# A change to a kernel

A Trainium2 kernel in Tile. Each change is traced through the code before it is run; then its result is given, and at the end why.

## The inputs

From the reference program:

~~~python
D_MODEL = 1024
BATCH = 1
SEQ = 256
DEPTH = 2
N_MEM = 256
MLSTM_HEADS = 4
MLSTM_HEAD_DIM = D_MODEL // 16
MLSTM_WIDTH = MLSTM_HEADS * MLSTM_HEAD_DIM
MLSTM_CHUNK = 64
MLSTM_CONV = 4
CONF_CHANNELS = D_MODEL // 4
CONF_KERNEL = 31
FOX_HEADS = 8
FOX_HEAD_DIM = D_MODEL // 16
FOX_WIDTH = FOX_HEADS * FOX_HEAD_DIM
FOX_BLOCK = 128
MIX_WIDTH = MLSTM_WIDTH + CONF_CHANNELS + FOX_WIDTH
XATTN_HEADS = 4
XATTN_HEAD_DIM = D_MODEL // 8
XATTN_WIDTH = XATTN_HEADS * XATTN_HEAD_DIM
D_FF = ((8 * D_MODEL // 3) + 255) // 256 * 256
N_EXPERTS = 8
TOP_K = 2
EXPERT_FF = D_FF
N_DENSE_LAYERS = (DEPTH + 1) // 2
N_MOE_LAYERS = DEPTH // 2
EPS = 1e-6
IN_SPLITS = (2 * MLSTM_WIDTH, MLSTM_WIDTH, MLSTM_WIDTH, MLSTM_HEADS, MLSTM_HEADS,
             2 * CONF_CHANNELS, FOX_WIDTH, FOX_WIDTH, FOX_WIDTH, FOX_HEADS)
IN_WIDTH = sum(IN_SPLITS)
IN_SPLIT_IDX = tuple(int(i) for i in np.cumsum(IN_SPLITS)[:-1])
kernel_name = "hybrid_mlstm_conformer_fox_moe_block"
~~~

The reference program's inputs, by name, type and shape:

~~~text
x: float32 [1, 256, 1024]
mem: float32 [1, 256, 1024]
norm_mix_w: float32 [2, 1024]
w_in: float32 [2, 1024, 3088]
mlstm_conv_w: float32 [2, 4, 512]
mlstm_conv_b: float32 [2, 512]
mlstm_b_i: float32 [2, 4]
mlstm_b_f: float32 [2, 4]
mlstm_norm_w: float32 [2, 256]
conf_conv_w: float32 [2, 31, 256]
conf_conv_b: float32 [2, 256]
conf_ln_w: float32 [2, 256]
conf_ln_b: float32 [2, 256]
fox_b_f: float32 [2, 8]
w_out: float32 [2, 1024, 1024]
norm_xattn_w: float32 [2, 1024]
norm_mem_w: float32 [2, 1024]
xattn_w_q: float32 [2, 1024, 512]
xattn_w_kv: float32 [2, 1024, 1024]
xattn_w_o: float32 [2, 512, 1024]
norm_ffn_w: float32 [2, 1024]
ffn_w_gate: float32 [1, 1024, 2816]
ffn_w_up: float32 [1, 1024, 2816]
ffn_w_down: float32 [1, 2816, 1024]
router_w: float32 [1, 1024, 8]
moe_w_gate: float32 [1, 8, 1024, 2816]
moe_w_up: float32 [1, 8, 1024, 2816]
moe_w_down: float32 [1, 8, 2816, 1024]
norm_final_w: float32 [1024]
~~~

## The kernel

This version passes the check below. Parts that the changes do not touch are left out, as marked.

~~~python
from contextlib import ExitStack, nullcontext
from itertools import chain, cycle, islice, repeat
import concourse.bass as bass
import concourse.tile as tile
from concourse import mybir
F32 = mybir.dt.float32
F32R = mybir.dt.float32r
BF16 = mybir.dt.bfloat16
I32 = mybir.dt.int32
AF = mybir.ActivationFunctionType
ALU = mybir.AluOpType
AX = mybir.AxisListType
PSUM = bass.MemoryType.PSUM
P = 128
T = 256
NT = T // P
D = 1024
KD = D // P
DEPTH = 2
FF = 2816
NFC = FF // 256
E = 8
EPS = 1e-6
NEG = -1e30
MAGIC = 1597463007.0
NSP = 132
NORMS = {"mix": 90, "xattn": 98, "mem": 106, "ffn": 114}
WOUT = (2, 3, 1, 0)
SEQ = ("ffmffcmf", "mcmmmcm")
# ... lines 30 to 36 stand in the diff
C = 64
NSHORT = 4
PLACES = (None, 0, 4, 1, 5, 2, 6, 3)
GROUPS = ((0,), (1, 2), (3, 4), (5, 6), (7,))
KEEP = 20
def run(gen):
    for _ in gen:
        pass
def order(pattern, **gens):
    for c in pattern:
        yield from islice(gens[c], 1)
class Norm:
    pass
class Halves:
    def __init__(self, *tiles):
        self.tiles = tiles
    def __getitem__(self, at):
        p, s = at
        h = s.start // 1024
        return self.tiles[h][p, s.start - h * 1024:s.stop - h * 1024]
class Trunk:
    def __init__(self, ctx, tc, a, out):
# ... lines 59 to 66 left out
    def weight_order(self):
        a, o = self.a, []
        rows = lambda w, j: w[j * 256:(j + 1) * 256, :].rearrange("(k p) n -> p k n", p=P)
        xk = lambda l, j: (("xk", l, j), a["xk"][l, j])
        for l in range(DEPTH):
# ... lines 72 to 80 left out
            o += [(("out", l, j), rows(a["w_out"][l], j)) for j in WOUT]
# ... lines 82 to 85 left out
            o += [(("xo", l, j), rows(a["xattn_w_o"][l], j)) for j in range(2)]
            if l == 0:
                o += [xk(l + 1, 0)]
            if l % 2 == 0:
                m = l // 2
                gu = [(("gu", l, fc, k), a["ffn_gu"][m, fc, k]) for fc in range(NFC) for k in range(2)]
                dn = [(("dn", l, fc), rows(a["ffn_w_down"][m], fc)) for fc in range(NFC)]
            else:
                m = l // 2
                gu = [(("gu", l, q * NFC + fc, k), self.expert_gu(m, q, fc, k))
                      for q in range(E) for fc in range(NFC) for k in range(2)]
                dn = [(("dn", l, q * NFC + fc), self.expert_dn(m, q, fc)) for q in range(E) for fc in range(NFC)]
# ... lines 98 to 106 left out
    def expert_gu(self, m, q, fc, hf):
        gu = self.a["moe_gu"]
        if q == 0:
            return gu[m, E - 1, fc, hf]
        return lambda: gu[m, bass.ds(self.ids[PLACES[q]], 1), fc, hf].rearrange("o p n -> p (o n)")
    def expert_dn(self, m, q, fc):
        dn = self.a["moe_w_down"]
        if q == 0:
            return dn[m, E - 1, fc * 256:(fc + 1) * 256, :].rearrange("(k p) n -> p k n", p=P)
        return lambda: dn[m, bass.ds(self.ids[PLACES[q]], 1), fc * 256:(fc + 1) * 256, :].rearrange(
            "o (k p) n -> p (o k) n", p=P)
    def load(self, src):
        src = src() if callable(src) else src
        slot = self.free.pop(0)
        st = slot()
        dst = st.rearrange("p (a b) -> p a b", b=src.shape[2]) if len(src.shape) == 3 else st
        self.fetched = self.nc.sync.dma_start(dst, src)
        return slot, st
    def halves(self, name):
        return Halves(*[next(self.pools[name]).tile([P, 1024], F32R, name=name) for _ in range(2)])
    def halve(self, slot, st):
# ... lines 128 to 136 left out
        self.free.append(slot)
        return wh, wl
    def spare(self):
        tile = self.big("wsp", F32, (P, 2048))
        self.free.append(lambda: tile)
        return self.free[-1]
    def stage(self):
        while self.free and self.nload < len(self.order):
            if self.free[0] is self.kept and self.nload >= len(self.order) - KEEP:
                self.free.pop(0)
# ... lines 147 to 160 left out
    def post(self, n, where, step):
        self.due.setdefault((self.now + n, where), []).append(step)
# ... lines 163 to 166 left out
    def high(self, i, q):
# ... lines 168 to 172 left out
        _, st, wh, _ = self.parts[i]
        s = slice(q * 1024, (q + 1) * 1024)
        self.nc.scalar.activation(wh[:, s], st[:, s], AF.Copy)
    def low(self, i, q):
        if i not in self.parts:
            return
        slot, st, wh, wl = self.parts[i]
# ... lines 180 to 182 left out
        if q == 1:
# ... lines 184 to 186 left out
            self.free.append(slot)
            self.stage()
    def slot(self, key, *products):
        t = self.nused
        assert self.order[t][0] == key, (self.order[t][0], key)
        self.now += 1
        if t + 1 < len(self.order) and t + 1 >= self.nsplit and t + 1 not in self.parts:
            self.high(t + 1, 0)
            self.high(t + 1, 1)
        self.places("act")
        self.high(t + 2, 0)
        self.low(t + 1, 0)
        self.places("dve mid", "act mid")
        self.high(t + 2, 1)
        self.low(t + 1, 1)
        w = self.ready.pop(key)
        products[0](*w)
        self.places("pe mid")
        products[1](*w)
        self.places("pe")
        self.nused += 1
    def rest(self):
        self.now += 1
        self.places("act", "dve mid", "act mid", "pe mid", "pe")
    def build(self):
# ... lines 212 to 220 stand in the diff
        self.sm = pool("sm", 4)
        self.t8 = pool("t8", 6)
        self.nr = pool("nr", 2)
        self.prm = const.tile([P, DEPTH, NSP], F32, name="prm")
        nc.sync.dma_start(self.prm, a["prm"].rearrange("l p n -> p l n"))
        x = self.x = const.tile([P, NT, D], F32, name="x")
        for i in range(NT):
            nc.sync.dma_start(x[:, i, :], a["x"][0, i * P:(i + 1) * P, :])
        self.onesb = const.tile([P, P], BF16, name="onesb")
        nc.gpsimd.memset(self.onesb, 1.0)
        self.warm(WARM[0])
        with tc.tile_pool(name="mid", bufs=1) as self.md, tc.tile_pool(name="wkb", bufs=2) as self.wb:
            with tc.tile_pool(name="tmp", bufs=1) as tmp:
                ii = tmp.tile([P, P], I32, name="ii")
                nc.gpsimd.iota(ii, pattern=[[1, P]], base=0, channel_multiplier=-1)
                jf = tmp.tile([P, P], F32, name="jf")
                nc.vector.tensor_copy(jf, ii)
                self.ident = const.tile([P, P], F32, name="ident")
                nc.vector.tensor_scalar(self.ident, jf, 0.0, None, op0=ALU.is_equal)
                self.identb = self.md.tile([P, P], BF16, name="identb")
                nc.vector.tensor_copy(self.identb, self.ident)
# ... lines 242 to 266 left out
                nc.gpsimd.iota(ei, pattern=[[1, E], [-1, E]], base=0, channel_multiplier=0)
                ef = tmp.tile([P, E, E], F32, name="ef")
                nc.vector.tensor_copy(ef, ei)
                self.before = const.tile([P, E, E], F32, name="before")
                nc.vector.tensor_scalar(self.before, ef, 0.0, None, op0=ALU.is_gt)
            self.norm = self.begin("mix", 0)
            blocks = [(i, b) for i in range(NT) for b in range(2)]
            with tc.manual_schedule(engines={mybir.EngineType.Activation, mybir.EngineType.DVE}):
                square = lambda i, b: self.square(x[:, i, b * 512:(b + 1) * 512], self.norm.ss[:, i, b:b + 1])
                for q in blocks[:2]:
                    square(*q)
                for i, b in blocks:
                    self.turn(self.norm, x[:, i, :], i, b)
                self.warm(WARM[1])
                self.ahead(1)
                for q in blocks[2:]:
                    square(*q)
                self.diagonals(self.norm)
                self.ahead(2)
            for l in range(DEPTH):
                self.mixer(l)
                self.xattn(l)
# ... lines 289 to 296 stand in the diff
            self.xg = [self.big("xg", shape=(P, 2 * KD * P)) for _ in range(2)]
            self.spare()
            self.kept = self.spare()
            self.moe(0, 1)
    def warm(self, n):
        if n:
            ps = self.psum(name="wm")
            for _ in range(n):
                self.nc.tensor.matmul(ps[:, 0:P], self.onesb, self.onesb, start=True, stop=True)
    def paced(self):
        return self.tc.issue_after(self.mark.ins) if self.mark is not None else nullcontext()
    def urgent(self):
        return self.tc.high_priority(URGENT)
    def weave(self, main, fill, gap):
        main, fill = iter(main), iter(fill)
        while True:
            with self.urgent():
                if next(main, None) is None:
                    return
            t = 0.0
            while t < gap:
                c = next(fill, None)
                if c is None:
                    break
                t += c
    def psum(self, shape=(P, 512), name="ps"):
        return self.ps.tile(list(shape), F32, name=name, tag="ps")
    def big(self, name, dt=F32R, shape=(P, KD, T)):
        return self.t8.tile(list(shape), dt, name=name, tag="t8")
    def m4(self, name, shape):
        return self.md.tile(list(shape), F32, name=name, tag="m4", bufs=5)
    def m2(self, name, shape, dt=F32):
        return self.md.tile(list(shape), dt, name=name, tag="m2", bufs=6)
    def b2(self, name, shape, dt=F32):
        return self.wb.tile(list(shape), dt, name=name, tag="b2", bufs=6)
    def b1(self, name, shape, dt=F32):
        return self.wb.tile(list(shape), dt, name=name, tag="b1", bufs=6)
# ... lines 334 to 340 left out
    def split(self, hi, lo, src, scale=None):
        self.split_hi(hi, src, scale)
        self.split_lo(hi, lo, src, scale)
    def split_hi(self, hi, src, scale=1.0):
        return self.nc.scalar.activation(hi, src, AF.Copy, scale=1.0 if scale is None else scale)
    def split_lo(self, hi, lo, src, scale=None):
        if scale is None:
            self.nc.vector.tensor_tensor(lo, src, hi.bitcast(F32), op=ALU.subtract)
        else:
            self.nc.vector.scalar_tensor_tensor(lo, src, scale, hi.bitcast(F32), op0=ALU.mult, op1=ALU.subtract)
    def rsqrt(self, v, n, y=None):
        nc, sm = self.nc, self.sm
        if y is None:
# ... lines 354 to 358 left out
        for _ in range(3):
# ... lines 360 to 363 left out
    def square(self, src, ss):
        junk = self.nr.tile([P, 512], BF16, name="junk", bufs=1)
        self.nc.scalar.activation(junk, src, AF.Square, scale=1.0 / 32, accum_out=ss)
    def begin(self, name, l):
# ... lines 368 to 370 left out
        n.h = [self.big(f"hT{s}") for s in "hl"]
        n.ss = self.nr.tile([P, NT, 2], F32, name="ss")
        n.col = n.row = n.dg = None
        n.keep = self.md if name == "mem" else self.nr
        n.todo = []
        return n
    def turn(self, n, src, i, b):
        nc = self.nc
        ps = self.psum((P, 4, P), "hnt")
# ... lines 380 to 382 left out
        for k, o in enumerate(parts):
            self.turned = self.split_hi(n.h[0][o], ps[:, k, :], n.w[:, o[1]:o[1] + 1])
        for k, o in enumerate(parts):
            self.split_lo(n.h[0][o], n.h[1][o], ps[:, k, :], n.w[:, o[1]:o[1] + 1])
    def columns(self, n, col=None):
        if n.col is None:
            v = self.nr.tile([P, NT], F32, name="ssv")
            self.nc.vector.scalar_tensor_tensor(v, n.ss[:, :, 0], EPS, n.ss[:, :, 1], op0=ALU.add, op1=ALU.add)
            n.col = self.rsqrt(v, NT, n.keep.tile([P, NT], F32, name="ncol") if col is None else col)
        return n.col
    def diagonals(self, n):
        n.dg = [self.nr.tile([P, P], F32, name="ndg") for _ in range(NT)]
# ... lines 395 to 397 left out
    def rows(self, n):
        if n.row is None:
            ps = self.psum(name="nrow")
            n.row = n.keep.tile([P, T], F32, name="nrow")
            for i, dg in enumerate(n.dg or self.diagonals(n)):
                self.nc.tensor.matmul(ps[:, i * P:(i + 1) * P], self.ones, dg, start=True, stop=True)
            self.nc.scalar.activation(n.row, ps[:, 0:T], AF.Copy)
        return n.row
    def both(self, n):
        return self.rows(n)[:, None, :].to_broadcast([P, 2, T])
# ... lines 408 to 435 left out
    def scaled(self, n, dst, j, sc=None):
        def post(ps):
            o = dst[:, 2 * j:2 * j + 2, :]
            if sc is None:
                self.mark = self.nc.vector.tensor_tensor(o, ps, self.both(n), op=ALU.mult)
            else:
                self.mark = self.nc.vector.scalar_tensor_tensor(o, ps, sc, self.both(n), op0=ALU.mult, op1=ALU.mult)
        return post
# ... lines 444 to 447 left out
    def fm(self, key, hT, post):
        wh, wl = self.w(*key)
        ps = self.psum((P, 2, T), "fm")
# ... lines 451 to 457 left out
        post(ps)
    def tm(self, keys, hT, post):
        ps = [self.psum(name="tm") for _ in range(NT)]
        for hf in range(2):
            wh, wl = self.w(*keys[hf])
            for i in range(NT):
# ... lines 464 to 470 left out
                if hf == 1:
                    post(i, ps[i])
    def project(self, keys, chunks, cT, last, norm):
        ps = [[self.psum(name="pr") for _ in range(2)] for _ in range(NT)]
# ... lines 475 to 487 left out
        for j in range(nk - last):
# ... lines 489 to 491 left out
        ws = [self.w(*keys[j]) for j in range(nk - last, nk)]
        for i in range(NT):
            for j in range(nk - last, nk):
                yield from part(i, j, ws[j - nk + last])
    def residual(self, i, n, ps, norm):
        xs = self.x[:, i, n * 512:(n + 1) * 512]
        with self.urgent():
            self.nc.vector.tensor_tensor(xs, xs, ps, op=ALU.add)
        self.square(xs, norm.ss[:, i, n:n + 1])
        norm.todo.append(lambda: self.turn(norm, self.x[:, i, :], i, n))
    def gate_weights(self, l):
        gw = self.m2("gwp", (P, KD, 64))
        self.nc.sync.dma_start(gw, self.a["w_gate"][l])
        g = [self.m2(f"gw{s}", (P, KD, 64), F32R) for s in "hl"]
        with self.tc.issue_after(self.halved.ins):
            self.split_hi(g[0], gw)
        self.split_lo(g[0], g[1], gw)
        return g, self.prm[0:12, l, 122:124]
    def gate_rows(self, psg, gb):
        nc, md = self.nc, self.md
        zg = md.tile([64, T], F32, name="zg")
        nc.vector.tensor_tensor(zg, psg[0:64, 0:T], self.rows(self.norm)[0:64, :], op=ALU.mult)
# ... lines 514 to 519 left out
        nc.scalar.activation(self.sm.tile([1, 1], F32, name="tab", bufs=1), lf[0:1, 0:1], AF.Exp)
# ... lines 521 to 539 left out
    def gate_cols(self):
# ... lines 541 to 543 left out
        ps = self.psum(name="gc")
# ... lines 545 to 549 left out
    def attend(self, heads, scores, values, lead):
# ... lines 551 to 573 left out
        def turn(h):
            pe, n = st[h]
            pt = self.psum(name="pt")
# ... lines 577 to 592 left out
    def fox(self, cat, fq, fk, fv):
        nc = self.nc
        po, made = {}, {}
        def scores(h):
            if h % 2 == 0:
                pair(h)
            return made.pop(h), ((0, 128), (128, 384)), 1.0
        def pair(h):
            ps = [self.psum(name="fs") for _ in range(2)]
# ... lines 602 to 615 left out
            made[h], made[h + 1] = ps
        def values(h, pT):
            if h % 2 == 0:
                po[h // 2] = self.psum(name="po")
            o = po[h // 2][(h % 2) * 64:(h % 2) * 64 + 64, 0:256]
# ... lines 621 to 623 left out
            if h % 2:
                c = 4 + h // 2
                self.split(cat[0][:, c, :], cat[1][:, c, :], po.pop(h // 2)[:, 0:256])
# ... lines 627 to 639 left out
    def conf_norm(self, cat, hc, lw, lb):
        nc, sm = self.nc, self.sm
        pm = self.psum(name="lm")
# ... lines 643 to 649 left out
        pc = self.psum(name="lv")
# ... lines 651 to 657 left out
        dg = [self.b1("dg", (P, P)) for _ in range(NT)]
# ... lines 659 to 661 left out
        pr = self.psum(name="lr")
# ... lines 663 to 672 left out
    def mlstm(self, cat, qk, v1, so, nw):
        nc, sm = self.nc, self.sm
        psh = [self.psum(name="mh") for _ in range(NT)]
        pv = [p[:, 0:260].rearrange("p (h d) -> p h d", d=65) for p in psh]
        sws = {}
        for h in range(5):
            if h < 4:
                pw = self.psum(name="mw")
# ... lines 681 to 687 left out
                if h % 2 == 0:
                    made = [self.psum(name="ms") for _ in range(2)]
                    for s in range(NT):
                        for k in range(2):
                            r = slice(k * 64, k * 64 + 64)
                            o = made[k][:, 0:256] if s == 0 else made[k][:, 256:384]
                            nc.tensor.matmul(o, qk[r, 2 + h // 2, s * P:(s + 1) * P], qk[r, h // 2, s * P:T],
                                             start=True, stop=True)
                ps = made[h % 2]
# ... lines 697 to 725 left out
        for i in range(NT):
            ps = self.psum(name="mt")
# ... lines 728 to 730 left out
            for c, o in enumerate(parts):
                self.split_hi(cat[0][o], ps[:, c * P:(c + 1) * P], nw[:, c:c + 1])
            for c, o in enumerate(parts):
                self.split_lo(cat[0][o], cat[1][o], ps[:, c * P:(c + 1) * P], nw[:, c:c + 1])
        yield 1.0
    def mixer(self, l):
# ... lines 737 to 749 left out
        cat = [self.big(f"cat{s}") for s in "hl"]
# ... lines 751 to 753 left out
        def glu(j):
            def post(ps):
                ag = self.b2("ag", (P, 2, T))
                nc.vector.tensor_tensor(ag, ps, self.both(norm), op=ALU.mult)
                sg = self.b1("sg", (P, T))
                nc.scalar.activation(sg, ag[:, 1, :], AF.Tanh, scale=0.5)
                nc.vector.scalar_tensor_tensor(u[:, j, 30:], sg, 1.0, ag[:, 0, :], op0=ALU.add, op1=ALU.mult)
            return post
        def conv(j):
            def post(ps):
                for b in range(2):
                    c = 2 * j + b
                    pad = self.b1("pad", (P, 3 + T))
                    nc.gpsimd.memset(pad[:, 0:3], 0.0)
                    nc.vector.tensor_tensor(pad[:, 3:], ps[:, b, :], self.rows(norm), op=ALU.mult)
                    cv = self.b1("cv", (P, T))
                    nc.vector.tensor_scalar(cv, pad[:, 3:], mw[:, c, 3:4], mb[:, c:c + 1], op0=ALU.mult, op1=ALU.add)
                    for t in range(3):
                        nc.vector.scalar_tensor_tensor(cv, pad[:, t:t + T], mw[:, c, t:t + 1], cv,
                                                       op0=ALU.mult, op1=ALU.add)
                    th = self.b1("th", (P, T))
                    nc.scalar.activation(th, cv, AF.Tanh, scale=0.5)
                    nc.vector.scalar_tensor_tensor(qk[:, c, :], th, 1.0, cv, op0=ALU.add, op1=ALU.mult)
            return post
# ... lines 778 to 794 left out
        psg = self.psum(name="gates")
# ... lines 796 to 821 left out
        mid = self.xk(l, 0) if l == 0 else iter(())
        run(taps)
        norm = self.conf_norm(cat, hc, lw, lb)
        self.weave(order(SEQ[0], f=attn, m=heads, c=norm), mid, 0.8)
        run(mid)
        self.weave(order(SEQ[1], c=norm, m=heads), islice(wout, 16), 0.8)
        run(wout)
    def xattn(self, l):
# ... lines 830 to 839 left out
        ox = [self.big(f"ox{s}", shape=(P, 4, T)) for s in "hl"]
        def scores(h):
            ps = self.psum(name="xs")
# ... lines 843 to 846 left out
        def values(h, pT):
            po = self.psum(name="xo")
            v = pT.rearrange("p (i m t) -> p m i t", i=2, m=2)
            for m in range(2):
                nc.tensor.matmul(po[:, 0:T], vx[:, m, h * P:(h + 1) * P], v[:, m], start=m == 0, stop=m == 1)
            self.split(ox[0][:, h, :], ox[1][:, h, :], po[:, 0:T])
# ... lines 853 to 855 left out
        if l == DEPTH - 1:
            self.o = self.spare()().rearrange("p (i d) -> p i d", i=NT)
            self.spare()
# ... lines 859 to 867 left out
    def dense(self, j, l):
# ... lines 869 to 876 left out
        ps = [[self.psum(name="fd") for _ in range(2)] for _ in range(NT)]
        def down(fc, hh, hl):
            wh, wl = self.w("dn", l, fc)
            for i in range(NT):
                ts = slice(i * P, (i + 1) * P)
                for n in range(2):
                    for k in range(2):
                        fs = slice(k * 1024 + n * 512, k * 1024 + (n + 1) * 512)
                        self.mm3(ps[i][n], hh[:, k, ts], hl[:, k, ts], wh[:, fs], wl[:, fs],
                                 fc == 0 and k == 0, fc == NFC - 1 and k == 1)
                    if fc == NFC - 1:
# ... lines 888 to 890 left out
        for fc in range(NFC):
            hid = [self.b2(f"hid{s}", (P, 2, T), F32R) for s in "hl"]
            for k in range(2):
                def post(gu):
                    g = self.m2("g", (P, 2, T))
                    nc.vector.tensor_tensor(g, gu, self.both(norm), op=ALU.mult)
                    s = self.b1("fs", (P, T))
                    nc.scalar.activation(s, g[:, 0, :], AF.Silu)
                    nc.vector.tensor_tensor(s, s, g[:, 1, :], op=ALU.mult)
                    self.split(hid[0][:, k, :], hid[1][:, k, :], s)
                run(self.fm(("gu", l, fc, k), hT, post))
                if k == 0 and todo:
                    down(*todo.pop(0))
            todo.append((fc, *hid))
# ... lines 905 to 911 left out
    def route(self, hT, fill):
        nc, md = self.nc, self.md
        pl = self.psum((P, NT, 2, E), name="rt")
# ... lines 915 to 923 left out
        g1, g2 = [self.wb.tile([P, 256], F32, name="es")[:, 0:NT * E * E].rearrange("p (i e f) -> p i e f", i=NT, e=E)
                  for _ in range(2)]
# ... lines 926 to 937 left out
        pp = self.psum(name="rt")
# ... lines 939 to 947 left out
    def sort(self, pos, gates, pp):
# ... lines 949 to 952 left out
        space = lambda n: self.wb.tile([P, 256], F32, name="es")[:, 0:n * F * F]
# ... lines 954 to 984 left out
        nc.vector.scalar_tensor_tensor(mx, num[:, 1, NSHORT - 1:NSHORT], float(P - C), num[:, 1, F - 1:F],
                                       op0=ALU.add, op1=ALU.max)
        nc.vector.tensor_tensor(mx, mx, cnt[:, E - 1:E], op=ALU.max)
        mxi = md.tile([P, 1], I32, name="mxi")
        nc.vector.tensor_copy(mxi, mx)
        self.ids = [nc.values_load(ids[0:1, r:r + 1], engines=[mybir.EngineType.SP], min_val=0, max_val=F - 1)
                    for r in range(F)]
        return *out, cap, mxi
    def moe(self, j, l):
        tc, nc, a, md, wb, sm = self.tc, self.nc, self.a, self.md, self.wb, self.sm
        hm = [md.tile([P, NT, D], F32R, name=f"hm{s}") for s in "hl"]
        norm = self.norm
        twice = md.tile([P, 2, C], BF16, name="twice")
        eye = md.tile([P, C], F32, name="eye")
        xs = md.tile([P, 2 * KD * C], F32R, name="xs")
        def halves(i, n):
            s = slice(n * 512, (n + 1) * 512)
            self.split(hm[0][:, i, s], hm[1][:, i, s], self.x[:, i, s])
        with tc.manual_schedule(engines={mybir.EngineType.DVE}), self.urgent():
            self.flush(norm)
            halves(0, 0)
# ... lines 1006 to 1011 stand in the diff
        def gather(lists, xg):
            oh = lists[0][0]
            lo = C if lists[0][1] else 0
            w = len(lists) * P - lo
            ohs = oh.rearrange("p i n s -> p i (n s)")
            xg = [t.rearrange("p (k s t) -> p k s t", s=2, t=C) if short else t.rearrange("p (s k t) -> p k s t", s=2, t=P)
                  for t, (_, short) in zip(xg, lists)]
            xr = wb.tile([P, len(lists)], F32, name=f"xr{len(lists)}")
            at = [slice(m * P + (C if short else 0), (m + 1) * P) for m, (_, short) in enumerate(lists)]
            ps = {}
            def products(k):
                ps[k] = self.psum(name="xg")
                for s in range(2):
                    for i in range(NT):
                        nc.tensor.matmul(ps[k][:, lo:lo + w], hm[1 - s][:, i, k * P:(k + 1) * P], ohs[:, i, lo:lo + w],
                                         start=s == 0 and i == 0, stop=s == 1 and i == NT - 1)
            def highs(k):
                for t, c in zip(xg, at):
                    self.split_hi(t[:, k, 0], ps[k][:, c], norm.w[:, k:k + 1])
            def lows(k):
                for t, c in zip(xg, at):
                    self.split_lo(t[:, k, 0], t[:, k, 1], ps[k][:, c], norm.w[:, k:k + 1])
            def scales():
                ps["r"] = self.psum(name="xr")
                for m in range(len(lists)):
                    for i in range(NT):
                        nc.tensor.matmul(ps["r"][:, m:m + 1], oh[:, i, m, :].bitcast(F32), rms[:, i:i + 1],
# ... lines 1039 to 1041 left out
            def steps():
                for k in range(KD):
                    products(k)
# ... lines 1045 to 1049 left out
            def spread(n):
                for k in range(KD):
                    self.post(n + k, "pe", lambda k=k: products(k))
                    self.post(n + k + 1, "act mid", lambda k=k: highs(k))
                    self.post(n + k + 2, "dve mid", lambda k=k: lows(k))
                self.post(n + KD, "pe", scales)
                self.post(n + KD + 1, "dve mid", keep_scales)
            return xg, xr, steps, spread
        turns, downs, adds = [], [], []
        def behind():
            for q in (turns, downs, adds):
                if q:
                    q.pop(0)()
        def drain():
            while turns or downs or adds:
                behind()
        def later(step):
            downs.append(step)
            if len(downs) == 1:
                downs.insert(0, lambda: None)
        def evacuate(ps, oh, gate):
            y = []
            po = self.psum(name="eo")
            for i in range(NT):
                nc.tensor.transpose(po[:, i * P:(i + 1) * P], oh[:, i, :].bitcast(F32), self.ident)
            oT = wb.tile([P, T], F32R, name="oT", bufs=1)
            nc.vector.tensor_copy(oT, po[:, 0:T])
            for n in range(2):
                yh = wb.tile([P, 512], F32R, name="yh")
                yl = wb.tile([P, 512], F32R, name="yl")
                self.split(yh, yl, ps[n])
                y.append((yh, yl))
            adds.append(lambda: None)
            for i in range(NT):
                adds.append(lambda i=i: scatter(i, oT, y, gate))
        def scatter(i, oT, y, gate):
            ts = slice(i * P, (i + 1) * P)
            for n in range(2):
                pz = self.psum(name="ez")
                nc.tensor.matmul(pz, oT[:, ts], y[n][1], start=True, stop=False)
                nc.tensor.matmul(pz, oT[:, ts], y[n][0], start=False, stop=True)
                xs = self.x[:, i, n * 512:(n + 1) * 512]
                nc.vector.scalar_tensor_tensor(xs, pz, gate(i), xs, op0=ALU.mult, op1=ALU.add)
        def expert(gu, dn, x, xr, oh, gate):
            ps = [self.psum(name="ed") for _ in range(2)]
            def turn(fc, s):
                pt = self.psum((P, 2, P), "et")
                for k in range(2):
                    nc.tensor.transpose(pt[:, k, :], s[:, k * P:(k + 1) * P], self.ident)
                hh = wb.tile([P, 2, P], F32R, name="ehh", bufs=3)
                hl = wb.tile([P, 2, P], F32R, name="ehl", bufs=3)
                self.split(hh, hl, pt)
                later(lambda: down(fc, hh, hl))
            def down(fc, hh, hl):
                wh, wl = dn(fc)
                for n in range(2):
                    for k in range(2):
                        fs = slice(k * 1024 + n * 512, k * 1024 + (n + 1) * 512)
                        self.mm3(ps[n], hh[:, k, :], hl[:, k, :], wh[:, fs], wl[:, fs],
                                 fc == 0 and k == 0, fc == NFC - 1 and k == 1)
                if fc == NFC - 1:
                    evacuate(ps, oh, gate)
            for fc in range(NFC):
                pg = self.psum(name="eg")
                for hf in range(2):
                    wh, wl = gu(fc, hf)
                    for k in range(4):
                        c = hf * 4 + k
                        fs = slice(k * 512, (k + 1) * 512)
                        self.mm3(pg, x[:, c, 0], x[:, c, 1], wh[:, fs], wl[:, fs], c == 0, c == KD - 1)
                s = wb.tile([P, 256], F32, name="es")
                nc.scalar.activation(s, pg[:, 0:256], AF.Silu, scale=xr)
# ... lines 1122 to 1128 stand in the diff
                fs = slice(k * 512, (k + 1) * 512)
                self.mm3(pg, x[:, c, 0], x[:, c, 1], wh[:, fs], wl[:, fs], c == 0, c == KD - 1)
            def chain(pg):
                s = wb.tile([P, 256], F32, name="es")
                h = [wb.tile([P, 2, P], F32R, name=f"eh{p}", bufs=3) for p in "hl"]
                pt = self.psum((P, 2, P), "et")
                def turn():
                    for k in range(2):
                        nc.tensor.transpose(pt[:, k, :], s[:, k * P:(k + 1) * P], self.ident)
                self.post(1, "act", lambda: nc.scalar.activation(s, pg[:, 0:256], AF.Silu, scale=xr))
                self.post(1, "dve mid", lambda: nc.vector.scalar_tensor_tensor(
                    s, pg[:, 256:512], xr, s, op0=ALU.mult, op1=ALU.mult))
                self.post(1, "pe", turn)
                self.post(2, "act", lambda: self.split_hi(h[0], pt))
                self.post(2, "dve mid", lambda: self.split_lo(*h, pt))
                return h
            def down(ps, h, n, k, start, stop, wh, wl):
                fs = slice(k * 1024 + n * 512, k * 1024 + (n + 1) * 512)
                self.mm3(ps[n], h[0][:, k, :], h[1][:, k, :], wh[:, fs], wl[:, fs], start, stop)
            return part, chain, down
        def short(x, xr):
            both = x.rearrange("p k s t -> p k (s t)")
            comb = wb.tile([P, C], F32, name="comb")
            nc.vector.tensor_scalar(comb, eye, xr, None, op0=ALU.mult)
            def part(pg, hf, k, wh, wl):
                c = hf * 4 + k
                fs = slice(k * 512, (k + 1) * 512)
                for w in (wl, wh):
                    nc.tensor.matmul(pg, both[:, c], w[:, fs], start=c == 0 and w is wl, stop=c == KD - 1 and w is wh)
            def chain(pg):
                g = wb.tile([P, 512], F32, name="eg", bufs=1)
                s = wb.tile([P, 256], F32, name="es")[:, 0:2 * C].rearrange("p (k t) -> p k t", t=C)
                h = wb.tile([P, 2, P], F32R, name="ehh", bufs=3)
                hs = h.rearrange("p k (s t) -> p k s t", t=C)
                pt = self.psum((P, 4, C), "et")
                def turn():
                    for b in range(4):
                        nc.tensor.matmul(pt[:, b, :], g[:, b * P:(b + 1) * P], comb, start=True, stop=True)
                self.post(1, "act", lambda: nc.scalar.activation(g, pg, AF.Copy))
                self.post(1, "pe mid", turn)
                self.post(2, "act", lambda: nc.scalar.activation(s, pt[:, 0:2, :], AF.Silu))
                self.post(2, "dve mid", lambda: nc.vector.tensor_tensor(s, s, pt[:, 2:4, :], op=ALU.mult))
                self.post(2, "act mid", lambda: self.split_hi(hs[:, :, 0, :], s))
                self.post(3, "dve mid", lambda: self.split_lo(hs[:, :, 0, :], hs[:, :, 1, :], s))
                return h
            def down(ps, h, n, k, start, stop, wh, wl):
                fs = slice(k * 1024 + n * 512, k * 1024 + (n + 1) * 512)
# ... lines 1176 to 1207 stand in the diff
                    self.slot(("gu", l, q * NFC + fc, hf), *[
                        lambda wh, wl, k=k: [part(pg, hf, j, wh, wl) for j in (k, k + 1)] for k in (0, 2)])
                h = chain(pg)
                def downs(fc=fc, h=h):
                    steps = [lambda wh, wl, n=n: [
                        down(ps, h, n, k, fc == 0 and k == 0, fc == NFC - 1 and k == 1, wh, wl) for k in range(2)]
# ... lines 1214 to 1221 stand in the diff
        groups = {}
        def lists_of(n):
            places = GROUPS[n]
            oh = wb.tile([P, NT, len(places), P], F32R, name="oh")
            which = [(oh, q % 2 == 1) for q in places]
            def mark(i, m, q):
                p = pos[:, i, E - 1:E] if q == 0 else by[0][:, i, PLACES[q]:PLACES[q] + 1]
                src = twice.rearrange("p s t -> p (s t)") if which[m][1] else self.slots
                return nc.vector.tensor_scalar(oh[:, i, m, :], src, p, None, op0=ALU.is_equal)
            marks = [lambda i=i, m=m, q=q: mark(i, m, q) for i in range(NT) for m, q in enumerate(places)]
            xg, xr, steps, spread = gather(which, [self.xg[q // 2 % 2] if q % 2 == 0 else xs for q in places])
            groups[n] = oh, xg, xr
            return marks, steps, spread
        def prepare():
            marks, steps, _ = lists_of(0)
            for m in marks:
                self.hold = m()
            return steps()
        def spread(n):
            marks, _, rest = lists_of(n)
            for i, m in enumerate(marks):
                self.post(1 + i, "dve mid", m)
            rest(1 + len(marks))
# ... lines 1245 to 1250 left out
        gates = md.tile([P, NT, E], F32, name="gates")
        nc.vector.tensor_tensor(nm, nm, rms, op=ALU.mult)
        for i in range(NT):
            nc.scalar.activation(gates[:, i, :], lg[:, i, :], AF.Exp, bias=nm[:, i:i + 1], scale=rms[:, i:i + 1])
        nc.vector.tensor_tensor(gates, gates, sel, op=ALU.mult)
        su = md.tile([P, NT], F32, name="esum")
        nc.vector.tensor_reduce(su, gates, axis=AX.X, op=ALU.add)
        nc.vector.reciprocal(su, su)
        nc.vector.tensor_tensor(gates, gates, su[:, :, None].to_broadcast([P, NT, E]), op=ALU.mult)
        *by, cap, mxi = self.sort(pos, gates, pp)
        nc.vector.tensor_copy(twice, self.slots[:, None, 0:C].to_broadcast([P, 2, C]))
        nc.vector.tensor_tensor(eye, self.ident[:, 0:C], self.ident[:, C:P], op=ALU.add)
        longest = nc.values_load(mxi[0:1, 0:1], min_val=0, max_val=T + P - C)
        with tc.manual_schedule(engines={mybir.EngineType.PE, mybir.EngineType.Activation, mybir.EngineType.DVE}):
            for n, places in enumerate(GROUPS):
                oh, xg, xr = groups.pop(n)
                for m, q in enumerate(places):
                    def at(fc):
                        if q == E - 1 and fc == NFC - 6:
                            self.final_weights()
                        if m == len(places) - 1 and fc == 2 and n + 1 < len(GROUPS):
# ... lines 1272 to 1281 stand in the diff
        cnt = md.tile([P, 1], F32, name="no")
        nc.vector.memset(cnt, 1.0)
        fetch = lambda src: self.halve(*self.load(src))
        gus, dns = a["moe_gu"], a["moe_w_down"]
        with tc.If(longest > P):
            with tc.For_i(0, E, 1) as ev:
                pick = sm.tile([P, E], F32, name="pick", bufs=1)
                nc.vector.tensor_scalar(pick, self.slots[:, 0:E], cnt[:, 0:1], None, op0=ALU.is_equal)
                nc.vector.tensor_scalar(cnt, cnt, 1.0, None, op0=ALU.add)
                col = sm.tile([P, 2, NT], F32, name="col", bufs=1)
                tmp = sm.tile([P, NT, E], F32, name="ptmp", bufs=1)
                for s, src in enumerate((pos, gates)):
                    nc.vector.tensor_tensor(tmp, src, pick[:, None, :].to_broadcast([P, NT, E]), op=ALU.mult)
                    nc.vector.tensor_reduce(col[:, s, :], tmp, axis=AX.X, op=ALU.add)
                off = sm.tile([P, 1], F32, name="off", bufs=1)
                nc.vector.tensor_tensor(pick, pick, cap, op=ALU.mult)
                nc.vector.tensor_reduce(off, pick, axis=AX.X, op=ALU.add)
                nc.vector.tensor_scalar(col[:, 0, :], col[:, 0, :], off, None, op0=ALU.subtract)
                oh = wb.tile([P, NT, 1, P], F32R, name="oh1", tag="oh")
                for i in range(NT):
                    nc.vector.tensor_scalar(oh[:, i, 0, :], self.slots, col[:, 0, i:i + 1], None, op0=ALU.is_equal)
                (xg,), xr, steps, _ = gather([(oh, False)], [self.xg[1]])
                run(steps())
                expert(lambda fc, hf: fetch(gus[j, bass.ds(ev, 1), fc, hf].rearrange("o p n -> p (o n)")),
                       lambda fc: fetch(dns[j, bass.ds(ev, 1), fc * 256:(fc + 1) * 256, :].rearrange(
                           "o (k p) n -> p (o k) n", p=P)),
                       xg, xr, oh[:, :, 0, :], lambda i: col[:, 1, i:i + 1])
                drain()
            self.final()
    def final_weights(self):
        nc = self.nc
        assert self.kept not in self.free
        self.wf = self.kept()[:, 0:D]
        ps = [self.psum((P, 4, P), "wf") for b in range(2)]
# ... lines 1316 to 1319 left out
        for k in range(8):
            b = k // 4
            self.post(1 + k, "dve mid", lambda k=k: diagonal(k))
            self.post(1 + k, "pe", lambda k=k: nc.tensor.matmul(ps[k // 4][:, k % 4, :], self.ones, dg[k], start=True, stop=True))
        for b in range(2):
            self.post(5 + 4 * b, "act", lambda b=b: nc.scalar.activation(
# ... lines 1326 to 1340 left out
def trunk(tc, a, out):
    with ExitStack() as ctx:
        Trunk(ctx, tc, a, out)
def pack(inputs):
# ... lines 1345 to 1349 left out
    def fm(m):
        L, _, n = m.shape
        return np.ascontiguousarray(m.reshape(L, KD, P, n // 256, 2, P).transpose(0, 3, 2, 4, 1, 5)).reshape(
            L, n // 256, P, 2 * KD * P)
    def tm(m):
        L = m.shape[0]
# ... lines 1356 to 1359 left out
    def chan(m):
        L = m.shape[0]
# ... lines 1362 to 1401 left out
~~~

## The check

Each version is built for the chip and then run in the instruction-level simulator with its race detector on. The run must end, and the outputs must be finite and agree with the reference within bounds. A version can fail by a data race, a semaphore race, a deadlock, NaN or inf, wrong values, a read of memory that it has not written, or a refusal by the build. The simulator fills memory that was never written with NaN and refuses most reads of bytes that still belong to an earlier tile. Tile gives a tile its slot at its first write; tiles of one tag take their slots in the order in which the code first writes them, while other ready work may be reordered; a deadlock over slots is found when the kernel is built.

## Change 1, to the kernel above

~~~diff
--- before.py
+++ after.py
@@ -30,7 +30,7 @@
 TAPS = (4, 2)
 LEAD = 1
 CUT = (512, 1024)
-STAGES = (4, 1)
+STAGES = 4
 HALVES = (5, {"wh": 2, "wl": 1})
 WARM = (40, 72)
 URGENT = 500
@@ -212,9 +212,9 @@
         tc, nc, ctx, a = self.tc, self.nc, self.ctx, self.a
         pool = lambda name, bufs, **k: ctx.enter_context(tc.tile_pool(name=name, bufs=bufs, **k))
         const = self.const = pool("const", 1)
-        self.wst = pool("wst", STAGES[0])
+        self.wst = pool("wst", STAGES)
         slot = lambda p: lambda: p.tile([P, 2048], F32, name="wst")
-        self.free = [slot(self.wst)] * STAGES[0]
+        self.free = [slot(self.wst)] * STAGES
         self.wp = pool("wp", HALVES[0])
         self.pools = {n: repeat(self.wp) for n in ("wh", "wl")}
         self.ps = pool("ps", 8, space=PSUM)
@@ -289,8 +289,7 @@
                 if l % 2 == 0:
                     self.dense(l // 2, l)
         with tc.tile_pool(name="emid", bufs=1) as self.md, tc.tile_pool(name="ewkb", bufs=2) as self.wb, \
-                tc.tile_pool(name="wst2", bufs=STAGES[1]) as wst2, ExitStack() as more:
-            self.free += [slot(wst2)] * STAGES[1]
+                ExitStack() as more:
             for n, k in HALVES[1].items():
                 p = more.enter_context(tc.tile_pool(name=f"{n}2", bufs=k))
                 self.pools[n] = cycle([self.wp] * HALVES[0] + [p] * k)
@@ -1006,6 +1005,8 @@
             halves(0, 1)
             halves(1, 0)
             lg, pos, sel, pp = self.route(norm.h, lambda: halves(1, 1))
+        for _ in range(2):
+            self.spare()
         self.split_ahead = 2
         self.cut = CUT[1]
         rms = norm.keep.tile([P, NT], F32, name="ncol")
@@ -1122,7 +1123,7 @@
                 nc.vector.scalar_tensor_tensor(s, pg[:, 256:512], xr, s, op0=ALU.mult, op1=ALU.mult)
                 behind()
                 turns.append(lambda fc=fc, s=s: turn(fc, s))
-        pending = []
+        pending, made = [], {}
         def long(x, xr):
             def part(pg, hf, k, wh, wl):
                 c = hf * 4 + k
@@ -1176,32 +1177,56 @@
                 for w in (wl, wh):
                     nc.tensor.matmul(ps[n], h[:, k], w[:, fs], start=start and w is wl, stop=stop and w is wh)
             return part, chain, down
-        def leave(ps, oh, gate):
-            y = [[wb.tile([P, 512], F32R, name=f"y{p}") for p in "hl"] for _ in range(2)]
+        def enter(oh, gate):
             po = self.psum(name="eo")
-            oT = wb.tile([P, T], F32R, name="oT", bufs=1)
+            oT = wb.tile([P, T], F32R, name="oT")
+            gs = wb.tile([P, 1], F32, name="gs", bufs=3)
             def rows():
                 for i in range(NT):
                     nc.tensor.transpose(po[:, i * P:(i + 1) * P], oh[:, i, :].bitcast(F32), self.ident)
-            def scatter(pz, i, n):
+                for i in range(NT):
+                    nc.tensor.matmul(po[:, T:T + 1], oh[:, i, :].bitcast(F32), gate(i), start=i == 0, stop=i == NT - 1)
+            def keep():
+                nc.vector.tensor_copy(oT, po[:, 0:T])
+                nc.vector.tensor_copy(gs, po[:, T:T + 1])
+            self.post(1, "pe", rows)
+            self.post(2, "dve mid", keep)
+            return oT, gs
+        def leave(ps, oT, gs):
+            y = [[wb.tile([P, 512], F32R, name=f"y{p}", bufs=4) for p in "hl"] for _ in range(2)]
+            for n in range(2):
+                self.post(1 + n, "act", lambda n=n: self.split_hi(y[n][0], ps[n], gs))
+                self.post(1 + n, "dve mid", lambda n=n: self.split_lo(*y[n], ps[n], gs))
+            return oT, y
+        def back(made, last):
+            pz = {(i, n): self.psum(name="ez") for n in range(2) for i in range(NT)} if last else {}
+            def products(i, n, m):
+                oT, y = made[m]
                 for v in y[n][::-1]:
-                    nc.tensor.matmul(pz, oT[:, i * P:(i + 1) * P], v, start=v is y[n][1], stop=v is y[n][0])
-            def add(pz, i, n):
+                    nc.tensor.matmul(pz[i, n], oT[:, i * P:(i + 1) * P], v, start=m == 0 and v is y[n][1],
+                                     stop=m == 1 and v is y[n][0])
+            def scatter(i, n):
+                if not last:
+                    pz[i, n] = self.psum(name="ez")
+                    products(i, n, 0)
+                products(i, n, 1)
+            def add(i, n):
                 xs = self.x[:, i, n * 512:(n + 1) * 512]
-                nc.vector.scalar_tensor_tensor(xs, pz, gate(i), xs, op0=ALU.mult, op1=ALU.add)
-            rows()
-            for n in range(2):
-                self.post(1 + n, "act", lambda n=n: self.split_hi(y[n][0], ps[n]))
-                self.post(1 + n, "dve mid", lambda n=n: self.split_lo(*y[n], ps[n]))
-            self.post(1, "dve mid", lambda: nc.vector.tensor_copy(oT, po[:, 0:T]))
-            for n in range(2):
-                for i in range(NT):
-                    pz = self.psum(name="ez")
-                    self.post(2 + 2 * n + i, "pe", lambda pz=pz, i=i, n=n: scatter(pz, i, n))
-                    self.post(3 + 2 * n + i, "dve mid", lambda pz=pz, i=i, n=n: add(pz, i, n))
+                nc.vector.tensor_tensor(xs, xs, pz[i, n], op=ALU.add)
+            def follow():
+                for n in range(2):
+                    for i in range(NT):
+                        self.post(2 + 2 * n + i, "pe", lambda i=i, n=n: scatter(i, n))
+                        self.post(3 + 2 * n + i, "dve mid", lambda i=i, n=n: add(i, n))
+            if last:
+                for n in range(2):
+                    for i in range(NT):
+                        products(i, n, 0)
+            return follow
         def expert_slots(q, kind, x, xr, oh, gate, at):
             ps = [self.psum(name="ed") for _ in range(2)]
             part, chain, down = kind(x, xr)
+            way = None
             for fc in range(NFC):
                 pg = self.psum(name="eg")
                 for hf in range(2):
@@ -1214,8 +1239,12 @@
                         for n in range(2)]
                     self.slot(("dn", l, q * NFC + fc), *steps)
                     if fc == NFC - 1:
-                        leave(ps, oh, gate)
+                        made[q % 2] = leave(ps, *way)
+                        if q % 2 and q < E - 1:
+                            back(made, False)()
                 at(fc)
+                if fc == 2:
+                    way = enter(oh, gate)
                 if pending:
                     pending.pop(0)()
                 pending.append(downs)
@@ -1272,10 +1301,12 @@
                             spread(n + 1)
                     gate = lambda i, q=q: gates[:, i, E - 1:E] if q == 0 else by[1][:, i, PLACES[q]:PLACES[q] + 1]
                     expert_slots(q, short if q % 2 else long, xg[m], xr[:, m:m + 1], oh[:, :, m, :], gate, at)
-            for _ in range(2):
-                self.rest()
+            self.rest()
+            follow = back(made, True)
+            self.rest()
             for step in pending:
                 step()
+            follow()
             while self.due:
                 self.rest()
         self.final()
~~~

### Trace

1. The diff, in order.
   - `STAGES` becomes 4. The pool `wst` keeps four [128, 2048] F32 slots.
   - The pool `wst2`, one slot of 2048*4 = 8192 bytes per partition, goes, and so does its entry in `self.free`.
   - In `moe`, after `route`, two more `self.spare()` calls run. They touch tag `t8`.
   - `made` is a new dict.
   - `leave` is divided into `enter` (PSUM `eo`, SBUF `oT`, `gs`), `leave` (`yh`/`yl` with bufs=4) and `back` (PSUM `ez`).
   - `expert_slots` calls `enter` at fc == 2, and `back` for odd q below 7.
   - The tail puts `back(made, True)` between the two rests and calls `follow()` after the pending downs.

2. Is `way` set before it is used? In one expert, each fc runs two `gu` slots, then `at`, then `enter` at fc 2, then the previous fc's downs. The downs of fc 10 run in the next expert's fc 0. `way` is a local of its own `expert_slots` frame and was set at fc 2. `leave(ps, *way)` therefore gets the right `oT` and `gs`.

3. Are `oT` (two slots) and `gs` (three) sufficient? Let the dn slot of expert 1, fc 10 be now = t, inside expert 2's fc 0.
   - `back(made, False)()` posts scatters at t+2, t+3, t+4, t+5 and adds at t+3 to t+6.
   - Expert 2 reaches fc 2 after the slots t+1, t+2 (gu), t+3 (dn), t+4, t+5 (gu).
   - `enter` then posts `rows` at t+6 and `keep` at t+7.
   - Expert 0's `oT` is last read at t+5, so the third `oT`, first written at t+7, finds a slot.
   - `gs` of expert 1 is last read at t+2.
   The middle pair (2, 3) and the last pair repeat these distances.

4. Are the `y` tiles held long enough? Expert 0's two `yh` and two `yl` live until t+5, and expert 1's two of each join them. That makes four per tag, and bufs=4 is exact. Expert 2's `leave` comes some thirty slots later. `evacuate` names the same tags without bufs=4, and `oT` with bufs=1. The Trainium skill does not say how unequal counts under one tag resolve, so nothing rests on that.

5. Are the arithmetic and the operands legal?
   - `po[:, T:T+1]` gets oh^T times gate, both fp32 in SBUF: [128 tokens, 128 slots] against [128, 1]. This gives one gate per slot.
   - The first such matmul starts with `start=i == 0`. Per the Trainium skill's PSUM page, this clears written-bits over the bank but not data, so the transposed columns 0 to 255 survive.
   - `split_hi(..., gs)` passes a [P, 1] scale, and `split_lo` uses the same one. The vector instruction has one PSUM tensor input.
   - Scaling slots before the scatter equals scaling tokens after it, since each used slot holds one token; otherwise `gather` would already mix rows.
   - For a short list, both 64-slot halves carry the gate, and `oT` adds them.

6. Do the PSUM groups in `back` accumulate properly? For each (i, n), the order is `yl` of m=0 with start, `yh` of m=0, `yl` of m=1, `yh` of m=1 with stop. Each tile is a full 2 KiB bank, so no other group clears its bits. In the tail, `made[1]` is replaced by `step()` before `follow()` posts any scatter, so m=1 reads expert 7's tiles.

7. Could the tail run out of the eight PSUM slots? At `back(made, True)`, `ed` of expert 7 holds two. The last `et` was read at dve mid of the first rest, and `pg` one slot earlier. Four `ez` make six. In the pair case, `ez` is taken at the scatter and read one slot later. No shortage appears here.

8. Now the `t8` pool: `self.t8 = pool("t8", 6)`. Do two more tiles fit? `spare` makes `self.big("wsp", F32, (P, 2048))`, a new `t8` tile each call, and appends `lambda: tile` to `self.free`. The tile is not given back by a load: the same tile is staged into again and again.
   - `xattn` with l == 1 makes A, `self.o = self.spare()()...`, and B, `self.spare()`.
   - `build` makes C, `self.spare()`, and D, `self.kept = self.spare()`.
   - `build` also makes two `xg` tiles of 2*8*128 = 2048 words.
   - `norm.h` is two `hT` tiles, written before `route` and last read there.

9. The count before the change: during `route`, A, B and two `hT` hold slots, and C and D, not yet written, make the claims six. After `route` the `hT` pair ends and `xg[0]`, `xg[1]` take its place. That is six again, with none left over.

10. The count after the change: `for _ in range(2): self.spare()` adds E and F after `route`, so the pair freed by `hT` is claimed by E and F as well as by `xg`. Eight tiles share six slots.

11. Do any of the eight end early enough?
    - A is the output tile `self.o` as well as staging.
    - D leaves `self.free` only when `self.nload >= len(self.order) - KEEP`, i.e. in the last 20 loads. It is then `self.wf`.
    - B, C, E and F cycle through `self.load` and `self.free.append(slot)` while 8*33 = 264 expert weight pieces stream.
    - `xg[0]` serves q = 0 and 4. `xg[1]` serves q = 2 and 6 and the overflow loop.
    Lines 147 to 160 of `stage` are left out. The printed test drops only `kept`.

12. Follow two assumed orders of first writes.
    - If E and F are loaded first, they get the `hT` slots, and the first write of `xg[0]` in `highs` has none. Expert 0's first `gu` product reads `xg[0]`. The engines are under `manual_schedule`, so later halvings, and with them the last uses of A to F, stand behind that product.
    - If `xg[0]` and `xg[1]` come first, the load into E waits for A, B, C, D or an `xg` to end. Each of those has accesses after the weight piece that E is to carry.
    Either way the wait closes on itself.

13. Could space refuse it first? The removed pool gives back 8192 bytes. `yh` and `yl` add 2*2*2048 = 8192, `oT` adds 1024, and `gs` is small. The growth is small, and the total cannot be formed from the printed lines.

14. Weighing: the new scatter path closes in its slots, its order and its arithmetic. The two added spares do not: six `t8` slots must hold A, B, C, D, E, F and both `xg` at once, on every schedule. The forecast is a slot deadlock found while the kernel is built. The remaining doubt is the hidden part of `stage`, and the unequal buffer counts under one tag.

Verdict before the run: it deadlocks (chance of passing: 13 in 100).

### Result

The version was refused by the build.

~~~text
AssertionError: In a pool, same tags must have the same bufs, align_bytes and offset, but bufs 1 != 2 or align_bytes 32 != 32 or offset None != None for oT
  line 1063, in behind: q.pop(0)()
  line 1103, in <lambda>: later(lambda: down(fc, hh, hl))
  line 1112, in down: evacuate(ps, oh, gate)
  line 1076, in evacuate: oT = wb.tile([P, T], F32R, name="oT", bufs=1)
~~~

## Trying a fix

The message says that tag `oT` was asked for with bufs 2 and bufs 1 in one pool: `enter` takes the default 2 of `ewkb`, while `evacuate` keeps `bufs=1`. Step 4 noticed the difference but left it unjudged. The same slip stands in `yh` and `yl`: `leave` says `bufs=4`, `evacuate` takes 2. The lower counts would starve the pairs (steps 3 and 4), so `evacuate` has to take the higher ones. The refusal came while the code was traced, before slots were given out. Steps 8 to 12 then stand: A, B, C, D and both `xg` fill the six `t8` slots, and the two added `self.spare()` calls make eight long-lived tiles. Raising `t8` would cost 16384 bytes per partition, so those two calls go.

~~~diff
--- before.py
+++ after.py
@@ -1006,6 +1006,4 @@
             halves(1, 0)
             lg, pos, sel, pp = self.route(norm.h, lambda: halves(1, 1))
-        for _ in range(2):
-            self.spare()
         self.split_ahead = 2
         self.cut = CUT[1]
@@ -1074,9 +1072,9 @@
             for i in range(NT):
                 nc.tensor.transpose(po[:, i * P:(i + 1) * P], oh[:, i, :].bitcast(F32), self.ident)
-            oT = wb.tile([P, T], F32R, name="oT", bufs=1)
+            oT = wb.tile([P, T], F32R, name="oT")
             nc.vector.tensor_copy(oT, po[:, 0:T])
             for n in range(2):
-                yh = wb.tile([P, 512], F32R, name="yh")
-                yl = wb.tile([P, 512], F32R, name="yl")
+                yh = wb.tile([P, 512], F32R, name="yh", bufs=4)
+                yl = wb.tile([P, 512], F32R, name="yl", bufs=4)
                 self.split(yh, yl, ps[n])
                 y.append((yh, yl))
~~~

All three shared tags now carry one count each, and `t8` again holds six long-lived tiles in six slots. Staging has eight tiles, four of `wst` and four spares, one fewer than before the change; `kept` should still leave the rotation within the last 20 loads. The removed 8192 bytes are spent on `yh` and `yl`, and `oT` and `gs` add over 1024 more, so space is the main risk, with the left-out lines of `stage` next. A pass is more likely than not. Chance of passing: 70 in 100.

The patched version passed the check.

The build now accepts the version and the check passes; it was not run on a chip. The patch cures the refused `oT` count. No run tested the `yh`/`yl` hunk or the removal of the spares alone, so the predicted `t8` deadlock stays unproven. The patch gives up the two extra staging tiles: eight remain, against nine before the change and ten meant by it.

## Why change 1 failed

The rule comes from the message: all tiles of one tag in one pool must have the same `bufs`, `align_bytes` and `offset`. Here only `bufs` differs. A tag defaults to the tile's name. The overflow path under `tc.If(longest > P)` is traced whatever `longest` is, after `expert_slots` has opened the tags. Before the change, `leave` and `evacuate` both asked for `bufs=1` on `oT` and left `yh` and `yl` at the default, so they agreed.

On a chip. The build refuses this version, so no program exists and nothing reaches a chip.

The trace in hindsight. Step 4 wrote down the deciding fact, "`evacuate` names the same tags without bufs=4, and `oT` with bufs=1", and closed it with "nothing rests on that". It left open how unequal counts resolve, and step 14 kept them only as the last of its doubts. The printed code points the other way: `ehh` has `bufs=3` at all its sites, and `oT` had `bufs=1` at both sites before the change.

Step 14 ranked the slot deadlock first, and its verdict names a failure that the build did not report. Its statement that the new scatter path closes in its slots holds for the counts that `enter` and `leave` ask for, which the patched version keeps. It overlooks that the build cannot grant those counts while `evacuate` asks for others under the same tags. The assertion is raised inside a `tile()` call during tracing, while slots are given out later, on leaving the context. The count in steps 8 to 12, eight claimants for six `t8` slots, was therefore not run, and the results neither confirm nor refute it. The patched version does not have that suspected fault, because it removes the two added `self.spare()` calls along with the mismatch.

The slot distances that step 3 counts for the first pair and the byte sums of step 13 recount correctly. The last sentence of step 3 is loose: it leaves out the pair (4, 5), and after the last pair no further expert calls `enter`.

To carry over. When a change alters `bufs` for a tile, find every other call under the same tag (the name, where no tag is given) in the same pool, including branches that the inputs may never take, and compare the counts. A mismatch stops the build at the `tile()` call, before any slot is assigned.
